# Reordering of stages in the gated-delta recurrence schedule: key/value turning, the full-width spread of the inverse, and the output gate

A Trainium2 kernel in raw Bass, reviewed for correctness before it was run.

## The reference

~~~python
import math
import jax, jax.numpy as jnp
from jax import lax
import numpy as np
D_MODEL = 1024
BATCH = 1
SEQ = 1024
DEPTH = 1
N_META = 16
D_MIX = D_MODEL
EPS = 1e-6
N_ATTN_HEADS = 8
ATTN_HEAD_DIM = 64
D_ATTN = N_ATTN_HEADS * ATTN_HEAD_DIM
Q_RANK = 256
KV_RANK = 128
N_IDX_HEADS = 4
IDX_DIM = 64
TOPK_MAX = 256
Q_BLOCK = 128
N_REL_BUCKETS = 32
REL_MAX_DIST = 128
N_GDN_HEADS = 4
GDN_HEAD_DIM = 128
D_GDN = N_GDN_HEADS * GDN_HEAD_DIM
CONV_WIDTH = 4
CHUNK = 64
IN_PROJ_SPLITS = (Q_RANK, KV_RANK, IDX_DIM, N_IDX_HEADS, D_ATTN, D_GDN, D_GDN, D_GDN, D_GDN, N_GDN_HEADS, N_GDN_HEADS)
D_IN_PROJ = Q_RANK + KV_RANK + IDX_DIM + N_IDX_HEADS + D_ATTN + 4 * D_GDN + 2 * N_GDN_HEADS
kernel_name = "hybrid_dsa_gdn_parallel_heads"
def _split_last(a, sizes):
    outs, start = [], 0
    for s in sizes:
        outs.append(a[..., start:start + s])
        start += s
    return outs
def _rms_norm(x, gain):
    xf = x.astype(jnp.float32)
    y = xf * lax.rsqrt(jnp.mean(xf * xf, axis=-1, keepdims=True) + EPS)
    return (y * gain.astype(jnp.float32)).astype(x.dtype)
def _l2_norm(x):
    return x * lax.rsqrt(jnp.sum(x * x, axis=-1, keepdims=True) + EPS)
def _pad_seq(a, before, after):
    widths = [(0, 0)] * a.ndim
    widths[1] = (before, after)
    return jnp.pad(a, widths)
def _t5_bucket(dist):
    n = jnp.maximum(dist, 0)
    max_exact = N_REL_BUCKETS // 2
    nf = jnp.maximum(n, 1).astype(jnp.float32)
    large = max_exact + (jnp.log(nf / max_exact) / math.log(REL_MAX_DIST / max_exact)
                         * (N_REL_BUCKETS - max_exact)).astype(jnp.int32)
    large = jnp.minimum(large, N_REL_BUCKETS - 1)
    return jnp.where(n < max_exact, n, large)
def _dsa_mixer(c_q, c_kv, k_idx, w_idx, g_cq, g_ckv, w_uq, w_ukv, w_q_idx, g_qn, g_kn, rel_table, topk):
    B, T, _ = c_q.shape
    cq = _rms_norm(c_q, g_cq)
    ckv = _rms_norm(c_kv, g_ckv)
    q = _rms_norm((cq @ w_uq).reshape(B, T, N_ATTN_HEADS, ATTN_HEAD_DIM), g_qn)
    k_lin, v = _split_last(ckv @ w_ukv, (D_ATTN, D_ATTN))
    k = _rms_norm(k_lin.reshape(B, T, N_ATTN_HEADS, ATTN_HEAD_DIM), g_kn)
    v = v.reshape(B, T, N_ATTN_HEADS, ATTN_HEAD_DIM)
    q_idx = (cq @ w_q_idx).reshape(B, T, N_IDX_HEADS, IDX_DIM)
    w_idx = w_idx * (N_IDX_HEADS ** -0.5)
    n_blk = -(-T // Q_BLOCK)
    Tp = n_blk * Q_BLOCK
    pad = Tp - T
    q_p, qi_p, wi_p = _pad_seq(q, 0, pad), _pad_seq(q_idx, 0, pad), _pad_seq(w_idx, 0, pad)
    k_p, v_p, ki_p = _pad_seq(k, 0, pad), _pad_seq(v, 0, pad), _pad_seq(k_idx, 0, pad)
    key_pos = jnp.arange(Tp, dtype=jnp.int32)
    scale = ATTN_HEAD_DIM ** -0.5
    def to_blocks(a):
        return jnp.moveaxis(a.reshape((B, n_blk, Q_BLOCK) + a.shape[2:]), 1, 0)
    def one_block(args):
        qb, qib, wb, t0 = args
        q_pos = t0 + jnp.arange(Q_BLOCK, dtype=jnp.int32)
        causal = key_pos[None, :] <= q_pos[:, None]
        idx_logits = jnp.einsum('bqhd,bsd->bqhs', qib, ki_p) * (IDX_DIM ** -0.5)
        idx_score = jnp.einsum('bqh,bqhs->bqs', wb, jax.nn.relu(idx_logits)).astype(jnp.float32)
        idx_score = jnp.where(causal[None], idx_score, -jnp.inf)
        _, sel = lax.top_k(idx_score, topk)
        valid = sel <= q_pos[None, :, None]
        kg = jax.vmap(lambda a, i: a[i])(k_p, sel)
        vg = jax.vmap(lambda a, i: a[i])(v_p, sel)
        bias = rel_table[_t5_bucket(q_pos[None, :, None] - sel)]
        logits = (jnp.einsum('bqhd,bqkhd->bqhk', qb, kg).astype(jnp.float32) * scale
                  + jnp.moveaxis(bias, -1, 2).astype(jnp.float32))
        logits = jnp.where(valid[:, :, None, :], logits, -jnp.inf)
        p = jax.nn.softmax(logits, axis=-1).astype(vg.dtype)
        return jnp.einsum('bqhk,bqkhd->bqhd', p, vg)
    t0s = jnp.arange(n_blk, dtype=jnp.int32) * Q_BLOCK
    out = lax.map(one_block, (to_blocks(q_p), to_blocks(qi_p), to_blocks(wi_p), t0s))
    return jnp.moveaxis(out, 0, 1).reshape(B, Tp, D_ATTN)[:, :T]
def _gdn_mixer(q, k, v, z, b, a, conv_w, a_log, dt_bias, g_out, n_front):
    B, T, _ = q.shape
    f32 = jnp.float32
    H, d = N_GDN_HEADS, GDN_HEAD_DIM
    qkv = jnp.concatenate([q, k, v], axis=-1).astype(f32)
    qkv = lax.conv_general_dilated(qkv, conv_w.astype(f32)[:, None, :], window_strides=(1,),
                                   padding=[(CONV_WIDTH - 1, 0)], dimension_numbers=('NWC', 'WIO', 'NWC'),
                                   feature_group_count=3 * D_GDN)
    qkv = jax.nn.silu(qkv)
    qc, kc, vc = _split_last(qkv, (D_GDN, D_GDN, D_GDN))
    qc = _l2_norm(qc.reshape(B, T, H, d)) * (d ** -0.5)
    kc = _l2_norm(kc.reshape(B, T, H, d))
    vc = vc.reshape(B, T, H, d)
    beta = jax.nn.sigmoid(b.astype(f32))
    g = -jnp.exp(a_log.astype(f32)) * jax.nn.softplus(a.astype(f32) + dt_bias.astype(f32))
    qc, kc, vc, beta, g = (_pad_seq(t, n_front, 0) for t in (qc, kc, vc, beta, g))
    Tc = T + n_front
    N = Tc // CHUNK
    def chunks4(t):
        return t.reshape(B, N, CHUNK, H, d).transpose(0, 3, 1, 2, 4)
    def chunks3(t):
        return t.reshape(B, N, CHUNK, H).transpose(0, 3, 1, 2)
    qc, kc, vc = chunks4(qc), chunks4(kc), chunks4(vc)
    beta, g = chunks3(beta), chunks3(g)
    decay = jnp.cumsum(g, axis=-1)
    tri = jnp.tril(jnp.ones((CHUNK, CHUNK), dtype=bool))
    strict = jnp.tril(jnp.ones((CHUNK, CHUNK), dtype=bool), -1)
    gamma = jnp.exp(jnp.where(tri, decay[..., :, None] - decay[..., None, :], -jnp.inf))
    kb = kc * beta[..., None]
    amat = jnp.eye(CHUNK, dtype=f32) + jnp.where(strict, jnp.einsum('bhncd,bhnsd->bhncs', kb, kc) * gamma, 0.0)
    u = lax.linalg.triangular_solve(amat, vc * beta[..., None], left_side=True, lower=True, unit_diagonal=True)
    w = lax.linalg.triangular_solve(amat, kb * jnp.exp(decay)[..., None], left_side=True, lower=True,
                                    unit_diagonal=True)
    aqk = jnp.where(tri, jnp.einsum('bhncd,bhnsd->bhncs', qc, kc) * gamma, 0.0)
    q_dec = qc * jnp.exp(decay)[..., None]
    k_dec = kc * jnp.exp(decay[..., -1:] - decay)[..., None]
    chunk_decay = jnp.exp(decay[..., -1])
    def step(S, xs):
        u_i, w_i, qd_i, kd_i, aqk_i, cd_i = xs
        v_new = u_i - jnp.einsum('bhcd,bhde->bhce', w_i, S)
        o = jnp.einsum('bhcd,bhde->bhce', qd_i, S) + jnp.einsum('bhcs,bhse->bhce', aqk_i, v_new)
        S = S * cd_i[..., None, None] + jnp.einsum('bhcd,bhce->bhde', kd_i, v_new)
        return S, o
    xs = tuple(jnp.moveaxis(t, 2, 0) for t in (u, w, q_dec, k_dec, aqk, chunk_decay))
    S0 = jnp.zeros((B, H, d, d), f32)
    _, o = lax.scan(step, S0, xs)
    o = o.transpose(1, 0, 3, 2, 4).reshape(B, Tc, H, d)[:, n_front:]
    o = _rms_norm(o, g_out) * jax.nn.silu(z.astype(f32).reshape(B, T, H, d))
    return o.reshape(B, T, D_GDN)
def _hybrid_layer(h, norm_gain, w_in, cq_norm_gain, ckv_norm_gain, w_uq, w_ukv, w_q_idx, q_norm_gain,
                  k_norm_gain, conv_w, a_log, dt_bias, gdn_norm_gain, w_out, rel_table, topk):
    hn = _rms_norm(h, norm_gain)
    proj = hn @ w_in
    (c_q, c_kv, k_idx, w_idx, z_attn, q_g, k_g, v_g, z_g, b_g, a_g) = _split_last(proj, IN_PROJ_SPLITS)
    o_attn = _dsa_mixer(c_q, c_kv, k_idx, w_idx, cq_norm_gain, ckv_norm_gain, w_uq, w_ukv, w_q_idx,
                        q_norm_gain, k_norm_gain, rel_table, topk) * jax.nn.silu(z_attn)
    o_gdn = _gdn_mixer(q_g, k_g, v_g, z_g, b_g, a_g, conv_w, a_log, dt_bias, gdn_norm_gain,
                       (-N_META) % CHUNK).astype(h.dtype)
    y = jnp.concatenate([o_attn.astype(h.dtype), o_gdn], axis=-1) @ w_out
    return h + y
def setup_inputs(seed: int = 0) -> dict:
    key = jax.random.key(seed)
    ks = jax.random.split(key, 20)
    nrm = jax.random.normal
    x = nrm(ks[0], (BATCH, SEQ, D_MODEL), jnp.float32)
    meta_tokens = nrm(ks[1], (N_META, D_MODEL), jnp.float32)
    rel_bias_table = 0.5 * nrm(ks[2], (N_REL_BUCKETS, N_ATTN_HEADS), jnp.float32)
    norm_gain = 1.0 + 0.02 * nrm(ks[3], (DEPTH, D_MODEL), jnp.float32)
    w_in = nrm(ks[4], (DEPTH, D_MODEL, D_IN_PROJ), jnp.float32) * D_MODEL ** -0.5
    cq_norm_gain = 1.0 + 0.02 * nrm(ks[5], (DEPTH, Q_RANK), jnp.float32)
    ckv_norm_gain = 1.0 + 0.02 * nrm(ks[6], (DEPTH, KV_RANK), jnp.float32)
    w_uq = nrm(ks[7], (DEPTH, Q_RANK, D_ATTN), jnp.float32) * Q_RANK ** -0.5
    w_ukv = nrm(ks[8], (DEPTH, KV_RANK, 2 * D_ATTN), jnp.float32) * KV_RANK ** -0.5
    w_q_idx = nrm(ks[9], (DEPTH, Q_RANK, N_IDX_HEADS * IDX_DIM), jnp.float32) * Q_RANK ** -0.5
    q_norm_gain = 1.0 + 0.02 * nrm(ks[10], (DEPTH, ATTN_HEAD_DIM), jnp.float32)
    k_norm_gain = 1.0 + 0.02 * nrm(ks[11], (DEPTH, ATTN_HEAD_DIM), jnp.float32)
    conv_w = nrm(ks[12], (DEPTH, CONV_WIDTH, 3 * D_GDN), jnp.float32) * CONV_WIDTH ** -0.5
    a_log = jnp.log(jax.random.uniform(ks[13], (DEPTH, N_GDN_HEADS), jnp.float32, minval=1.0, maxval=16.0))
    dt = jnp.exp(jax.random.uniform(ks[14], (DEPTH, N_GDN_HEADS), jnp.float32,
                                    minval=math.log(1e-3), maxval=math.log(1e-1)))
    dt_bias = dt + jnp.log(-jnp.expm1(-dt))
    gdn_norm_gain = 1.0 + 0.02 * nrm(ks[15], (DEPTH, GDN_HEAD_DIM), jnp.float32)
    w_out = nrm(ks[16], (DEPTH, D_MIX, D_MODEL), jnp.float32) * D_MIX ** -0.5
    return {"x": x, "meta_tokens": meta_tokens, "rel_bias_table": rel_bias_table, "norm_gain": norm_gain,
            "w_in": w_in, "cq_norm_gain": cq_norm_gain, "ckv_norm_gain": ckv_norm_gain, "w_uq": w_uq,
            "w_ukv": w_ukv, "w_q_idx": w_q_idx, "q_norm_gain": q_norm_gain, "k_norm_gain": k_norm_gain,
            "conv_w": conv_w, "a_log": a_log, "dt_bias": dt_bias, "gdn_norm_gain": gdn_norm_gain,
            "w_out": w_out}
def reference(x, meta_tokens, rel_bias_table, norm_gain, w_in, cq_norm_gain, ckv_norm_gain, w_uq, w_ukv,
              w_q_idx, q_norm_gain, k_norm_gain, conv_w, a_log, dt_bias, gdn_norm_gain, w_out):
    B, S, _ = x.shape
    topk = min(TOPK_MAX, S // 4)
    meta = jnp.broadcast_to(meta_tokens[None].astype(x.dtype), (B, N_META, D_MODEL))
    h = jnp.concatenate([meta, x], axis=1)
    for l in range(DEPTH):
        h = _hybrid_layer(h, norm_gain[l], w_in[l], cq_norm_gain[l], ckv_norm_gain[l], w_uq[l], w_ukv[l],
                          w_q_idx[l], q_norm_gain[l], k_norm_gain[l], conv_w[l], a_log[l], dt_bias[l],
                          gdn_norm_gain[l], w_out[l], rel_bias_table, topk)
    return h[:, N_META:]
_drawn_inputs = setup_inputs
def setup_inputs(seed=0):
    import zlib
    import numpy as np
    out = dict(_drawn_inputs(seed))
    spreads = {}
    factors = {'rel_bias_table': 3.254,
     'norm_gain': 4.288,
     'cq_norm_gain': 8.0,
     'ckv_norm_gain': 8.0,
     'q_norm_gain': 8.0,
     'k_norm_gain': 8.0,
     'gdn_norm_gain': 7.46}
    for name, (base, spread) in spreads.items():
        noise = np.random.default_rng([zlib.crc32(name.encode()), seed]).standard_normal(out[name].shape)
        drawn = base * np.exp(spread * noise) if base else spread * noise
        out[name] = __import__('jax').numpy.asarray(drawn.astype(out[name].dtype))
    for name, factor in factors.items():
        out[name] = (out[name] * factor).astype(out[name].dtype)
    return out
~~~

## The kernel before

This version passed the check below.

Parts that the change does not touch are left out, as marked.

~~~python
import math
from contextlib import ExitStack
import concourse.bass as bass
import numpy as np
from concourse import mybir
F32 = mybir.dt.float32
BF16 = mybir.dt.bfloat16
I32 = mybir.dt.int32
ALU = mybir.AluOpType
ACT = mybir.ActivationFunctionType
AX = mybir.AxisListType
D, SEQ, META, EPS = 1024, 1024, 16, 1e-6
T = META + SEQ
HA, DA = 8, 64
HG, DG = 4, 128
HI = 4
TOPK = 256
CONV = 4
NB = SEQ // 128
NT = NB + 1
ROWS = [META] + [128] * NB
OFF = [0] + [META + 128 * i for i in range(NB)]
KEYS = [META + 128 * (i + 1) for i in range(NB)]
SC0 = [sum(KEYS[:i]) for i in range(NB + 1)]
KD = D // 128
NA = 460
CHUNKS = [[(0, 272), (272, 656), (656, 1040)]] * 11 + [[(0, 448), (448, 848), (848, 1040)]]
FILL = -1.0e30
LOWEST = -3.0e38
MASKED = -1.5e38
TOPBITS = 32
N_REL = 32
N_R = 6
SKEW = 383
def rel_onehot():
    dist = np.arange(SKEW, dtype=np.int32)[::-1] - 127
    n = np.maximum(dist, 0)
    nf = np.maximum(n, 1).astype(np.float32)
    large = 16 + (np.log(nf / 16) / math.log(128 / 16) * 16).astype(np.int32)
    bucket = np.where(n < 16, n, np.minimum(large, 31))
    out = np.zeros((N_REL, SKEW), np.float32)
    out[bucket, np.arange(SKEW)] += 1.0
    out[N_REL - 1, :] -= 1.0
    return out
LEVELS = [2, 4, 8, 16, 32, 64]
PACE = 8
def levels(t):
    return LEVELS[:3] if t == 0 else LEVELS
def pre_list(t):
    return ["nat", "kk", "cc"] + [f"{c}{l}" for l in levels(t) for c in "xy"]
JOIN = 12
FIRST = [0, 2] + [JOIN + PACE * k for k in range(NT - 2)]
RECUR = [JOIN + 3, JOIN + 6] + [FIRST[t] + len(pre_list(t)) for t in range(2, NT)]
REC_0 = [(["v"], []), (["os"], []), (["ks"], [])]
REC_AT = [(["v"], []), ([], ["os"]), (["p0"], []), (["g", "p1"], []), (["p2"], ["yt", "ks"]), (["c", "p3"], []),
          (["p4", "p5", "f0"], []), (["p6", "p7", "f1"], [])]
LAST_TILE, BEFORE = NT - 1, NT - 2
RUN_DOWN = [[(LAST_TILE, "x64"), (BEFORE, "p4")], [(LAST_TILE, "y64"), (BEFORE, "p5"), (BEFORE, "f0")],
            [(LAST_TILE, "v"), (BEFORE, "p6")], [(LAST_TILE, "os"), (BEFORE, "p7"), (BEFORE, "f1")],
            [(LAST_TILE, "g"), (LAST_TILE, "p0")], [(LAST_TILE, "yt"), (LAST_TILE, "p1"), (LAST_TILE, "c")]] + [
            [(LAST_TILE, stage)] for stage in ("p2", "p3", "p4", "p5", "f0", "p6", "p7", "f1")]
def stage_at(t, slot):
    k = slot - FIRST[t]
    if t == 0 and k >= 2:
        k = k - 2 if k >= 4 else -1
    stages = pre_list(t)
    return stages[k] if 0 <= k < len(stages) else None
def slot_list():
    slots = []
    for slot in range(FIRST[LAST_TILE] + pre_list(LAST_TILE).index("x64")):
        order = []
        def pre(t):
            stage = stage_at(t, slot)
            if stage:
                order.extend((t, name) for name in (["rb"] if stage == "nat" and t in (0, 2) else []) + [stage])
        def rec(part):
            for t in range(NT):
                k, plan = slot - RECUR[t], REC_AT if t else REC_0
                if 0 <= k < len(plan):
                    for stage in plan[k][part]:
                        if stage == "ks":
                            order.extend([(t + 1, stage)] if t + 1 < NT else [])
                        else:
                            order.append((t, stage))
        older = [t for t in range(NT) if t < 2 or slot - FIRST[t] >= PACE]
        for t in older:
            pre(t)
        rec(0)
        for t in range(NT):
            if t not in older:
                pre(t)
        rec(1)
        order.extend((t, "rb") for t in [1, *range(3, NT)] if FIRST[t] == slot + 1)
        slots.append(order)
    return slots + RUN_DOWN
def pe_steps(t, stage):
    return {"nat": ["kn", "vn"], "os": ["o"] * (t > 0) + ["s"] * (t < NT - 1), "p5": ["out0"], "p7": ["out"],
            "f0": [], "f1": [], "c": [], "g": [], "rb": []}.get(stage, [] if stage[0] == "p" else [stage])
def dve_steps(t, stage):
    if stage[0] == "y" and stage != "yt":
        l = int(stage[1:])
        if l <= 16:
            return [f"tc{l}", f"ttc{l}", f"ttf{l}"] + ["tf16"] * (l == 16)
        return ["tfa", "tfb", "ttfa", "ttf32"] if l == 32 else ["ttf64"]
    return {"nat": ["kdec", "bv"], "rb": ["ga", "gq"], "ks": ["u0", "u1", "u2", "u"],
            "kk": ["at", "aq"], "cc": ["t1", "tc1", "ttc1", "ttf1"], "v": ["vnew"],
            "os": (["s0", "s1", "s2", "s"] if t else ["s"]) if t < NT - 1 else [], "g": ["y0", "y1", "y2", "y"],
            "f0": ["out0"], "f1": ["out"]}.get(stage, [])
def act_steps(t, stage):
    if stage[0] == "x":
        return [stage]
    return {"rb": [f"{g}{h}" for g in ("ga", "gq") for h in range(4)] + (["eq"] if t else []), "c": ["yt"],
            "os": ["so0", "so1", "so2", "so3", "ln", "ro"] if t else []}.get(stage, [])
def pool_steps(t, stage):
    ls = levels(t)
    if stage == "kk":
        return [f"m{l}" for l in ls[:2]]
    if stage[0] == "x":
        k = ls.index(int(stage[1:])) + 2
        return [f"m{ls[k]}"] if k < len(ls) else []
    return {"rb": ["qd"], "v": ["zg"]}.get(stage, []) if t else []
class Steps:
    def __init__(self, order, steps):
        self.value = {}
        for t, stage in order:
            for name in steps(t, stage):
                assert (t, name) not in self.value
                self.value[t, name] = len(self.value) + 1
    def __call__(self, t, name):
        return self.value[t, name]
def hybrid(nc, x, meta, rel, norm_gain, w_in, g_cq, g_ckv, w_uq, w_ukv, w_qi, g_qn, g_kn, conv_w, a_log,
           dt_bias, g_gdn, w_out, onehot, out):
    ctx = ExitStack()
    with ctx:
        def sb(name, shape, dt=F32):
            return ctx.enter_context(nc.sbuf_tensor(name, shape, dt))
        def sem(name):
            return ctx.enter_context(nc.semaphore(name))
        areaH = sb("areaH", [128, KD * T])
        areaW = sb("areaW", [128, 2 * KD * 512])
        areaC = sb("areaC", [128, 12 * (CONV - 1 + T)])
        areaQ = sb("areaQ", [128, 4 * SEQ + 4 * T + NT * 512])
        scores = sb("scores", [128, SC0[NB]])
        tmp = sb("tmp", [128, 2 * T])
        staging = sb("staging", [128, T])
        zst = staging[:, 0:1024].rearrange("p (s n) -> p s n", s=2)
        junk = sb("junk", [128, T], BF16)
        class Area:
            def __init__(self, ap):
                self.ap, self.at = ap, 0
            def take(self, *shape):
                n = int(np.prod(shape))
                v = self.ap[:, self.at:self.at + n]
                self.at += n
                assert self.at <= self.ap.shape[1], (self.at, self.ap.shape)
                if len(shape) == 2:
                    v = v.rearrange("p (a b) -> p a b", a=shape[0])
# ... lines 158 to 173 left out
        PADT = CONV - 1 + T
# ... lines 175 to 178 left out
        R = areaQ[:, 0:N_R * T].rearrange("p (r t) -> p r t", r=N_R)
        a = Area(areaH)
        L = a.take(6, T)
# ... lines 182 to 199 left out
        def blocks(free, n):
            return [free.pop(0).rearrange("p (h t) -> p h t", h=HG) for _ in range(n)]
        kdec, bv, TTf, aq = (blocks(early, 2) + blocks(middle, 1) + blocks(late, 1) for _ in range(4))
        qd = blocks(late, 1) + blocks(early, 1) + blocks(middle, 1) + blocks(late, 1)
        AT, ATm0, ATm1, Tf, Xf = (blocks(early, 2) for _ in range(5))
        rowb = areaH[:, 6 * T:6 * T + 2048].rearrange("p (s c h t) -> p s c h t", s=2, c=2, h=HG)
        ATm = [ATm0, ATm1]
        compact = [early.pop(0) for _ in range(2)]
        TTc, Tc, Xc = ([b[:, 128 * j:128 * j + 128].rearrange("p (h t) -> p h t", h=HG) for b in compact]
                       for j in range(3))
        vnew, S = blocks(middle, 2)
# ... lines 211 to 255 left out
        ps = ctx.enter_context(nc.psum_tensor("ps", [128, 8, 512], F32))
        pf = ps[:, :, :].rearrange("p b n -> p (b n)")
        row_d = nc.dram_tensor("bias_row_scratch", [HA, SKEW], F32).ap()
        skew_d = nc.dram_tensor("skew_scratch", [HA, 128 * SKEW], F32).ap()
        za_d = nc.dram_tensor("gate_a_scratch", [NB, 128, 4, 128], F32).ap()
        zg_d = nc.dram_tensor("gate_g_scratch", [SEQ, 512], F32).ap()
        rv_d = nc.dram_tensor("row_factor_scratch", [2 * NT * 4, 128], F32).ap()
        oa_d = nc.dram_tensor("attn_scratch", [NB, 128, 512], F32).ap()
# ... lines 264 to 292 left out
        SLOTS = slot_list()
        REST = [entry for slot in SLOTS[JOIN + 3:] for entry in slot]
        ORDER = [entry for slot in SLOTS for entry in slot]
        PE, DV, AC, PO = (Steps(ORDER, f) for f in (pe_steps, dve_steps, act_steps, pool_steps))
        N_CONST, N_DCONST, N_PAR = 22, 3, 16 * 12
# ... lines 298 to 307 left out
        NP = HA * NB // 2
        HP = HA // 2
        LAG = 2
# ... lines 311 to 313 left out
        BLOCK = [4, 7, 6, 5, 3, 2, 1, 0]
        FULL = HP * BLOCK.index(NB - 1)
        GRP = [(p, tiles) for p in range(NP) for tiles in tiles_of(BLOCK[p // HP])]
        G0 = [sum(len(tiles_of(BLOCK[q // HP])) for q in range(p)) for p in range(NP + 1)]
        SQ_TILES = [(0, 4), (4, 7), (7, 9)]
        SQ = [(g, n) for g in range(2) for n in range(3)]
        SQP = 4
        EARLY = HP * (NB - 3)
# ... lines 322 to 348 left out
        RING = ring_steps()
        FLAT = [e for now in RING for e in now]
        AT_RING = {e[:2]: c for c, e in enumerate(FLAT)}
# ... lines 352 to 354 left out
        NARROW = sum(len(now) for now in RING[:EARLY + 3])
# ... lines 356 to 383 left out
        GROUPS = [None, zc, zc + 2048, zc + 512, zc + 1024, zc + 1536]
        WFREE = {2: (s_pA, NT), 3: (s_z, NB), 4: (s_z, 2 * NB), 5: (s_ch, 12)}
        CONV_POOL = 10
# ... lines 387 to 392 left out
        GATES = [(0,)] + [(2 * t - 1, 2 * t) for t in range(1, 7)] + [(13,), (14,), (15,)]
        QBANK = [1, 3, 5, 7]
        NQ = HI // 2 * (NB - 1)
        def index_at(p, par):
            return 2048 * (p % 2) + 1024 * par
        LAST = NB - 1
        TAIL, ROOM = KEYS[LAST] - 1024, KEYS[LAST - 1]
        assert NP + LAG + 1 - EARLY == JOIN + 3
        G_ABS, G_GG, G_DEC = 5, 8, 9
        G_CB, G_ALL = 14, 16
        ctx.enter_context(nc.allow_non_contiguous_dma(reason="gains and conv taps, a few KB, go one to a partition"))
        block = ctx.enter_context(nc.Block())
        @block.sync
        def _(sp):
# ... lines 407 to 463 left out
            def load_rows(t):
                if t >= 2:
                    sp.wait_ge(g_dve, DV(t - 2, "gq"))
                    if t > 2:
                        sp.wait_ge(g_act, AC(t - 2, "eq"))
# ... lines 469 to 501 left out
            def store(t):
                u = t - 1
                if t == NT - 1:
                    sp.wait_ge(g_dve, DV(t, "out0"))
                    sp.dma_start(out[0, 128 * u:128 * u + 128, 0:512], xres[u % 2][:, 0:512]).then_inc(s_out[u % 2], 16)
                    sp.wait_ge(g_dve, DV(t, "out"))
                    sp.dma_start(out[0, 128 * u:128 * u + 128, 512:D], xres[u % 2][:, 512:D]).then_inc(s_out[u % 2], 16)
                    return
                sp.wait_ge(g_dve, DV(t, "out"))
                sp.dma_start(out[0, 128 * u:128 * u + 128, :], xres[u % 2]).then_inc(s_out[u % 2], 16)
            for t in range(1, NT):
# ... lines 513 to 526 left out
        def _(pool):
# ... lines 528 to 601 left out
            def recurrent(entries):
                for t, stage in entries:
                    if stage == "rb" and t:
                        pool.wait_ge(g_act, AC(t, "eq"))
                        q = qd[t % 4]
                        nc.gpsimd.tensor_tensor(q, q, conv[:, 0:4, 3 + OFF[t]:3 + OFF[t] + 128],
                                                ALU.mult).then_inc(g_pool, 1)
                    if stage == "kk":
                        pool.wait_ge(g_dve, DV(t, "at"))
                        if t >= 2:
                            pool.wait_ge(g_pe, PE(t - 2, f"x{levels(t - 2)[-1]}"))
                        mask(t, 0)
                        mask(t, 1)
                    if stage[0] == "x":
                        k = levels(t).index(int(stage[1:]))
                        if k + 2 < len(levels(t)):
                            pool.wait_ge(g_pe, PE(t, stage))
                            mask(t, k + 2)
                    if stage == "v" and t:
                        u = t - 1
                        pool.wait_ge(s_zg[u % 2], 16 * (u // 2 + 1))
                        z4 = zG[u % 2].rearrange("p (h d) -> p h d", h=HG)
                        nc.gpsimd.tensor_tensor(z4, z4, all_heads(ggd, 128), ALU.mult).then_inc(g_pool, 1)
            for p in range(NP):
# ... lines 626 to 642 left out
                if p > EARLY:
                    recurrent(SLOTS[p - EARLY - 1])
            for slot in SLOTS[NP - EARLY - 1:JOIN + 3]:
                recurrent(slot)
            recurrent(REST)
        @block.scalar
        def _(act):
            A = nc.scalar.activation
# ... lines 651 to 714 left out
            for n in range(HI * (NB - 1)):
# ... lines 716 to 721 left out
                if n == 7:
                    query(3)
                if n // HI == LAST - 2 and n % 2:
                    relu_rest(n % HI // 2)
            def norm_kq(t):
# ... lines 727 to 772 left out
            for m in range(11):
                for j in range(3):
                    conv_in(m, j)
                    if j == 1 and m:
                        conv_out(m - 1)
                if m == 0:
# ... lines 779 to 809 left out
            def recurrent(entries):
                for t, stage in entries:
                    n, s_, r_ = ROWS[t], t % 2, t % 4
                    b0, b1 = level_banks(t)
                    if stage == "rb":
                        for name, buf in (("ga", AT[s_]), ("gq", aq[r_])):
                            act.wait_ge(g_dve, DV(t, name))
                            for h in range(HG):
                                A(buf[0:n, h, 0:n], buf[0:n, h, 0:n], ACT.Exp, bias=cb[0:n, t, h:h + 1]).then_inc(g_act, 1)
# ... lines 819 to 829 left out
                    if stage == "c":
                        act.wait_ge(g_pe, PE(t, "yt"))
                        nc.scalar.copy(yT, heads(5)).then_inc(g_act, 1)
                    if stage == "os" and t:
                        act.wait_ge(g_pe, PE(t, "o"))
                        if t > 1:
                            act.wait_ge(g_dve, DV(t - 1, "y"))
                        for h in range(HG):
                            A(junk[:, 128 * h:128 * h + 128], ps[:, 5, 128 * h:128 * h + 128], ACT.Square,
# ... lines 839 to 873 left out
        def _(dve):
            V = nc.vector
# ... lines 876 to 957 left out
            for n in range(HI * (NB - 1)):
# ... lines 959 to 970 left out
                if n == 5:
                    dve.wait_ge(s_gp, 1)
                    p1 = ps[:, 1, 0:8 * NT].rearrange("p (c t h) -> p c t h", c=2, h=4)
                    V.tensor_copy(dec, p1[:, 0])
                    glink(V.tensor_copy(tot, p1[:, 1]))
                    assert g[0] == G_DEC, g
            NI = NB - 1
# ... lines 978 to 1066 left out
            def read_ring(what, k):
# ... lines 1068 to 1070 left out
                if what == "turn":
                    dve.wait_ge(s_o, slot_free(k))
                    copy_group(V.tensor_copy, k).then_inc(s_rd, 1)
                elif what == "ssqT":
                    g, (lo, hi) = SQ[k][0], SQ_TILES[k % 3]
                    per_tile = bank.rearrange("p (t h r) -> p t h r", t=4, r=32)[:, :, :, 0]
# ... lines 1077 to 1079 left out
                    V.tensor_copy(ssq[:, full:hi, 4 * g:4 * g + 4], per_tile[:, full - lo:hi - lo]).then_inc(s_rd, 1)
                elif what == "rows":
                    V.tensor_copy(sums[0:2 * NT * 4, 0:128], bank[0:2 * NT * 4, 0:128]).then_inc(s_rd, 1)
                elif what == "meta":
                    V.tensor_copy(Lm.rearrange("p (g r) t -> p g r t", r=2)[:, :, k, :],
                                  bank[:, 0:HP * META].rearrange("p (g t) -> p g t", g=HP)).then_inc(s_rd, 1)
# ... lines 1086 to 1100 left out
            bd32 = masks[:, 6, :].rearrange("p (b t) -> p b t", b=4).unsqueeze(1).broadcast_to([128, HG, 4, 32])
            def spread(dst, src):
                return V.tensor_tensor(dst.rearrange("p h (b t) -> p h b t", b=4),
                                       src.unsqueeze(2).broadcast_to([128, HG, 4, 32]), bd32, ALU.mult)
            def norm_keys(t):
                n, s_, r_ = ROWS[t], t % 2, t % 4
                dve.wait_ge(g_pe, PE(t, "kn"))
                V.tensor_tensor(kdec[r_][0:n], bank(place(t)[0])[0:n], per_head(skd[0:n, t], n), ALU.mult).then_inc(g_dve, 1)
                dve.wait_ge(g_pe, PE(t, "vn"))
                V.tensor_tensor(bv[r_][0:n], bank(place(t)[1])[0:n], per_head(beta[0:n, t], n), ALU.mult).then_inc(g_dve, 1)
            def exponents(t):
                n, s_, r_ = ROWS[t], t % 2, t % 4
                dve.wait_ge(s_rvl[s_], 32 * (t // 2 + 1))
                if t >= 2:
                    dve.wait_ge(g_pool, PO(t - 2, f"m{levels(t - 2)[-1]}"))
                if t >= 4:
                    dve.wait_ge(g_pe, PE(t - 4, "s"))
                V.tensor_tensor(AT[s_][0:n, :, 0:n], rowb[0:n, s_, 0, :, 0:n], all_heads(maskS[0:n, 0:n], n, n),
                                ALU.add).then_inc(g_dve, 1)
                V.tensor_tensor(aq[r_][0:n, :, 0:n], rowb[0:n, s_, 1, :, 0:n], all_heads(maskI[0:n, 0:n], n, n),
                                ALU.add).then_inc(g_dve, 1)
            def corrected(t):
                r_ = t % 4
                dve.wait_ge(g_pe, PE(t, "ks"))
                for h in range(HG):
                    V.scalar_tensor_tensor(bv[r_][:, h, :], bank(4)[:, h, :], skbe[:, t, h:h + 1], bv[r_][:, h, :],
                                           ALU.mult, ALU.add).then_inc(g_dve, 1)
            def products(t):
                n, s_, r_ = ROWS[t], t % 2, t % 4
                kk = pf[0:n, 512 * place(t)[0]:512 * place(t)[0] + 1024].rearrange("p (h g t) -> p h g t", h=HG, g=2)
                at, q = AT[s_], aq[r_]
                dve.wait_ge(g_pe, PE(t, "kk"))
                dve.wait_ge(g_act, AC(t, "gq3"))
                V.tensor_tensor(at[0:n, :, 0:n], kk[:, :, 1, 0:n], at[0:n, :, 0:n], ALU.mult).then_inc(g_dve, 1)
                V.tensor_tensor(q[0:n, :, 0:n], kk[:, :, 0, 0:n], q[0:n, :, 0:n], ALU.mult).then_inc(g_dve, 1)
            def base(t):
                s_, r_ = t % 2, t % 4
                b0, b1 = level_banks(t)
                blocks_ = ps[:, b0, 0:128].rearrange("p (h t) -> p h t", h=HG)
                dve.wait_ge(g_pe, PE(t, "cc"))
                V.tensor_tensor(blocks_, blocks_, all_heads(negc1, 128, 32), ALU.mult).then_inc(g_dve, 1)
                dve.wait_ge(g_dve, DV(t, "t1"))
                V.tensor_tensor(TTc[s_], blocks_, all_heads(ic, 128, 32), ALU.add).then_inc(g_dve, 1)
                dve.wait_ge(g_dve, DV(t, "tc1"))
                V.transpose(flat(Tc[s_]), flat(TTc[s_])).then_inc(g_dve, 1)
                spread(TTf[r_], TTc[s_]).then_inc(g_dve, 1)
            def merge(t, l):
                s_, r_ = t % 2, t % 4
                b0, b1 = level_banks(t)
                dve.wait_ge(g_pe, PE(t, f"y{l}"))
                if l <= 16:
                    V.tensor_tensor(Tc[s_], Tc[s_], ps[:, b1, 0:128].rearrange("p (h t) -> p h t", h=HG),
                                    ALU.subtract).then_inc(g_dve, 1)
                    dve.wait_ge(g_dve, DV(t, f"tc{l}"))
                    V.transpose(flat(TTc[s_]), flat(Tc[s_])).then_inc(g_dve, 1)
                    dve.wait_ge(g_dve, DV(t, f"ttc{l}"))
                    spread(TTf[r_], TTc[s_]).then_inc(g_dve, 1)
                    if l == 16:
                        spread(Tf[s_], Tc[s_]).then_inc(g_dve, 1)
                else:
                    if l == 32:
                        for q in (1, 3):
                            new, old = slice(32 * q, 32 * q + 32), slice(32 * q - 32, 32 * q)
                            V.tensor_tensor(Tf[s_][new, :, old], Tf[s_][new, :, old],
                                            ps[new, 2 * s_, 0:128].rearrange("p (h t) -> p h t", h=HG),
                                            ALU.subtract).then_inc(g_dve, 1)
                        for q in (1, 3):
                            new, old = slice(32 * q, 32 * q + 32), slice(32 * q - 32, 32 * q)
                            V.tensor_tensor(TTf[r_][old, :, new], TTf[r_][old, :, new],
                                            ps[old, 2 * s_ + 1, 0:128].rearrange("p (h t) -> p h t", h=HG),
                                            ALU.subtract).then_inc(g_dve, 1)
                    else:
                        V.tensor_tensor(TTf[r_][0:64, :, 64:128], TTf[r_][0:64, :, 64:128],
                                        ps[0:64, 2 * s_ + 1, 0:256].rearrange("p (h t) -> p h t", h=HG),
                                        ALU.subtract).then_inc(g_dve, 1)
            def state(t):
                dve.wait_ge(g_pe, PE(t, "s"))
                if t == 0:
                    V.tensor_copy(S, bank(4)).then_inc(g_dve, 1)
                    return
                for h in range(HG):
                    V.scalar_tensor_tensor(S[:, h, :], S[:, h, :], cd[:, t, h:h + 1], bank(4)[:, h, :], ALU.mult,
                                           ALU.add).then_inc(g_dve, 1)
            def gate_tile(t):
                u = t - 1
                dve.wait_ge(g_act, AC(t, "ro"))
                dve.wait_ge(g_pool, PO(t, "zg"))
                if u >= 2:
                    dve.wait_ge(g_pe, PE(t - 2, "yt"))
                for h in range(HG):
                    V.scalar_tensor_tensor(ygdn[u % 2][:, 128 * h:128 * h + 128], bank(5)[:, h, :],
                                           ro[:, h:h + 1], zG[u % 2][:, 128 * h:128 * h + 128], ALU.mult,
                                           ALU.mult).then_inc(g_dve, 1)
            def recurrent(entries):
                for t, stage in entries:
                    u = t - 1
                    if stage == "nat":
                        norm_keys(t)
                    elif stage == "rb":
                        exponents(t)
                    elif stage == "kk":
                        products(t)
                    elif stage == "cc":
                        base(t)
                    elif stage == "ks":
                        corrected(t)
                    elif stage == "v":
                        dve.wait_ge(g_pe, PE(t, "v"))
                        V.tensor_copy(vnew[0:ROWS[t]], bank(4)[0:ROWS[t]]).then_inc(g_dve, 1)
                    elif stage == "os" and t < NT - 1:
                        state(t)
                    elif stage == "g":
                        gate_tile(t)
                    elif stage[0] == "y" and stage != "yt":
                        merge(t, int(stage[1:]))
                    elif stage in ("f0", "f1"):
                        half_ = int(stage[1])
                        part = slice(512 * half_, 512 * half_ + 512)
                        dve.wait_ge(g_pe, PE(t, "out" if half_ else "out0"))
                        dve.wait_ge(s_xr[u % 2], 16 * (u // 2 + 1))
                        V.tensor_tensor(xres[u % 2][:, part], ps[:, 6 + half_, :], xres[u % 2][:, part],
                                        ALU.add).then_inc(g_dve, 1)
            for step in range(NP + LAG + 1):
                ops = logit_ops(step) if step < NP else []
                if ops:
                    dve.wait_ge(s_S, step + 1)
                    if step >= 3:
                        dve.wait_ge(s_ring, AT_RING["turn", G0[step - 2] - 1] + 1)
                if step == FULL:
                    read_ring("meta", 0)
                    read_ring("meta", 1)
                    dve.wait_ge(s_rd, ring_read(AT_RING["meta", 1])[1])
                if LAG <= step < NP and (step - LAG) % HP == HP - 1 or step == NP:
                    i = (step - LAG) // HP
                    dve.wait_ge(s_P, HA * (i + 1))
                    V.reciprocal(rinv[:, i % 2, :], rs[:, HA * i:HA * i + HA]).then_inc(s_ri, 1)
                for op in ops:
                    logits(*op)
                if step > LAG + 1 and (step - LAG - 1) % HP == HP - 1:
                    gate_block((step - LAG - 1) // HP)
                for what, k, who in RING[step]:
                    if who == "D" and what != "meta":
                        read_ring(what, k)
                if step == EARLY:
                    dve.wait_ge(s_o, G0[EARLY - HP])
                    glink(V.memset(AT[0], 0.0))
                    assert g[0] == G_ALL, g
                if step >= EARLY:
                    recurrent(SLOTS[step - EARLY])
                if step == SQP + len(SQ) + 2:
                    dve.wait_ge(s_ga, 4)
                    glink(V.scalar_tensor_tensor(rv1, ssq[:, :, 4:8], -0.5, dec, ALU.mult, ALU.add))
                    glink(V.tensor_tensor(rv1, rv1, lnb, ALU.add))
                    V.scalar_tensor_tensor(rv2, ssq[:, :, 0:4], -0.5, dec, ALU.mult, ALU.add)
                    glink(V.scalar_tensor_tensor(cb, ssq[:, :, 4:8], -0.5, dec, ALU.mult, ALU.subtract))
                    glink(V.tensor_scalar(rv2, rv2, -0.5 * math.log(DG), None, ALU.add))
                    glink(V.tensor_tensor(t2[:, :, 0:4], cb, tot, ALU.add))
# ... lines 1258 to 1263 left out
        def _(pe):
# ... lines 1265 to 1453 left out
            def weigh(k):
                p, tiles = GRP[k]
                i, g = p // HP, p % HP
                if i and k == G0[HP * i]:
                    pe.wait_ge(s_on, i)
                pe.wait_ge(*ring_read(AT_RING["turn", k]))
# ... lines 1460 to 1496 left out
            def recurrent(entries):
                for t, stage in entries:
                    n, s_, r_, u = ROWS[t], t % 2, t % 4, t - 1
                    cols = slice(3 + OFF[t], 3 + OFF[t] + n)
                    b0, b1 = place(t) if stage in ("nat", "kk") else level_banks(t)
                    if stage == "nat":
                        if t == 1:
                            pe.wait_ge(g_dve, DV(0, "aq"))
                        if t == 2:
                            pe.wait_ge(s_red, 2 * NP)
                        if t >= 2:
                            pe.wait_ge(g_dve, DV(t - 2, f"ttf{levels(t - 2)[-1]}"))
                        for b, g in ((b0, 1), (b1, 2)):
                            for h in range(HG):
                                ins = turn(ps[0:n, b, 128 * h:128 * h + 128], conv4[:, g, h, cols], ident)
                            ins.then_inc(g_pe, 1)
                    elif stage == "kk":
                        pe.wait_ge(g_dve, DV(t, "bv"))
                        for h in range(HG):
                            o = pf[0:n, 512 * b0 + 256 * h:512 * b0 + 256 * h + 256]
                            ins = mm(o.rearrange("p (g t) -> p g t", g=2)[:, :, 0:n], conv4[:, 1, h, cols],
                                     conv4[:, 0:2, h, cols], start=True, stop=True)
                        ins.then_inc(g_pe, 1)
                    elif stage == "cc":
                        pe.wait_ge(g_dve, DV(t, "aq"))
                        for b in range(4):
                            rows = slice(32 * b, 32 * b + 32)
                            ins = mm(ps[rows, b0, 0:128].rearrange("p (h t) -> p h t", h=HG), ident[:, rows],
                                     AT[s_][:, :, rows], start=True, stop=True)
                        ins.then_inc(g_pe, 1)
                    elif stage[0] == "x":
                        l = int(stage[1:])
                        k = levels(t).index(l)
                        pe.wait_ge(g_pool, PO(t, f"m{l}"))
                        pe.wait_ge(g_dve, DV(t, {2: "ttc1", 64: "tfb"}.get(l, f"tc{l // 2}")))
                        for h in range(HG):
                            if l <= 32:
                                for b in range(4):
                                    rows = slice(32 * b, 32 * b + 32)
                                    ins = mm(ps[rows, b0, 32 * h:32 * h + 32], ATm[k % 2][s_][:, h, rows], Tc[s_][:, h, :],
                                             start=True, stop=True)
                            else:
                                ins = mm(ps[64:128, b0, 64 * h:64 * h + 64], ATm[k % 2][s_][:, h, 64:128], Tf[s_][:, h, 0:64],
                                         start=True, stop=True)
                        ins.then_inc(g_pe, 1)
                    elif stage[0] == "y" and stage != "yt":
                        l = int(stage[1:])
                        pe.wait_ge(g_act, AC(t, f"x{l}"))
                        pe.wait_ge(g_dve, DV(t, f"ttf{l // 2}"))
                        for h in range(HG):
                            if l <= 16:
# ... lines 1548 to 1562 left out
                        ins.then_inc(g_pe, 1)
                    elif stage == "ks":
                        pe.wait_ge(g_dve, DV(t - 1, "s"))
                        for h in range(HG):
                            ins = mm(col(4, h), conv4[:, 1, h, cols], S[:, h, :], start=True, stop=True)
                        ins.then_inc(g_pe, 1)
                    elif stage == "v":
                        pe.wait_ge(g_dve, DV(t, f"ttf{levels(t)[-1]}"))
                        pe.wait_ge(g_dve, DV(t, "u" if t else "bv"))
                        if t == 0:
                            pe.wait_ge(s_on, NB)
                        for h in range(HG):
                            ins = mm(ps[0:n, 4, 128 * h:128 * h + 128], TTf[r_][0:n, h, 0:n], bv[r_][0:n, h, :],
                                     start=True, stop=True)
                        ins.then_inc(g_pe, 1)
                    elif stage == "os":
                        pe.wait_ge(g_dve, DV(t, "vnew"))
                        if t:
                            pe.wait_ge(g_pool, PO(t, "qd"))
                            if t > 1:
                                pe.wait_ge(g_act, AC(t - 1, "yt"))
                            for h in range(HG):
                                mm(col(5, h), qd[r_][:, h, :], S[:, h, :], start=True, stop=False)
                                ins = mm(col(5, h), aq[r_][:, h, :], vnew[:, h, :], start=False, stop=True)
                            ins.then_inc(g_pe, 1)
                        for h in range(HG if t < NT - 1 else 0):
                            ins = mm(col(4, h), kdec[r_][0:n, h, :], vnew[0:n, h, :], start=True, stop=True)
                        if t < NT - 1:
                            ins.then_inc(g_pe, 1)
                    elif stage == "yt":
                        pe.wait_ge(g_dve, DV(t, "y"))
                        for j in range(4):
                            ins = turn(ps[:, 5, 128 * j:128 * j + 128], ygdn[u % 2][:, 128 * j:128 * j + 128], ident)
                        ins.then_inc(g_pe, 1)
                    elif stage[0] == "p":
                        if stage == "p0":
                            if t == 1:
                                pe.wait_ge(s_w[0], 16 * (2 + 3))
                                pe.wait_ge(s_w[1], 16 * (3 + 3))
                            pe.wait_ge(s_yc[u % 2], 16 * (u // 2 + 1))
                            if t > 1:
                                pe.wait_ge(g_dve, DV(t - 1, "out0"))
                        if stage == "p2" and t > 1:
                            pe.wait_ge(g_dve, DV(t - 1, "out"))
                        if stage == "p4":
                            pe.wait_ge(g_act, AC(t, "yt"))
                        q = int(stage[1])
                        part, half_ = q // 4, q // 2 % 2
# ... lines 1611 to 1615 left out
            for step in range(NP + LAG + 1):
# ... lines 1617 to 1624 left out
                for what, k, _ in RING[step]:
                    if what == "ssqT":
                        turn_sums(k)
                    elif what == "ssq":
                        sum_squares(k)
                    elif what == "rows":
                        turn_rows()
                    elif what == "turn":
                        turn_group(k)
                    elif what == "scale":
                        scale_rows(k)
                if step >= EARLY:
                    recurrent(SLOTS[step - EARLY])
            recurrent(REST)
_INS = ["x", "meta_tokens", "rel_bias_table", "norm_gain", "w_in", "cq_norm_gain", "ckv_norm_gain", "w_uq", "w_ukv",
        "w_q_idx", "q_norm_gain", "k_norm_gain", "conv_w", "a_log", "dt_bias", "gdn_norm_gain", "w_out", "onehot"]
def kernel(**inputs):
# ... lines 1642 to 1646 left out
    for name in _INS:
        arr = np.ascontiguousarray(inputs[name])
        arrays[f"in_{name}"] = arr
        args.append(nc.dram_tensor(f"in_{name}", arr.shape, mybir.dt.from_np(arr.dtype), kind="ExternalInput").ap())
    y = nc.dram_tensor("y", (1, SEQ, D), F32, kind="ExternalOutput").ap()
# ... lines 1652 to 1655 left out
~~~

## The change

The change shortens what the PE and VectorE wait for in the steady-state recurrence. For tiles after the third, the key/value transposes (`nat`) move to the front of their slot, so that the PE has work ready at once. The block-diagonal spread into `Tf`, needed only from level 32 on, leaves the level-16 merge and becomes its own stage `d`, placed later in the same slot. The output gate `g` moves behind the younger tile's work, because its consumer `yt` comes only in the next slot.

~~~diff
--- before.py
+++ after.py
@@ -51,9 +51,9 @@
 JOIN = 12
 FIRST = [0, 2] + [JOIN + PACE * k for k in range(NT - 2)]
 RECUR = [JOIN + 3, JOIN + 6] + [FIRST[t] + len(pre_list(t)) for t in range(2, NT)]
 REC_0 = [(["v"], []), (["os"], []), (["ks"], [])]
-REC_AT = [(["v"], []), ([], ["os"]), (["p0"], []), (["g", "p1"], []), (["p2"], ["yt", "ks"]), (["c", "p3"], []),
+REC_AT = [(["v"], []), ([], ["os"]), (["p0"], []), (["p1"], ["g"]), (["p2"], ["yt", "ks"]), (["c", "p3"], []),
           (["p4", "p5", "f0"], []), (["p6", "p7", "f1"], [])]
 LAST_TILE, BEFORE = NT - 1, NT - 2
 RUN_DOWN = [[(LAST_TILE, "x64"), (BEFORE, "p4")], [(LAST_TILE, "y64"), (BEFORE, "p5"), (BEFORE, "f0")],
             [(LAST_TILE, "v"), (BEFORE, "p6")], [(LAST_TILE, "os"), (BEFORE, "p7"), (BEFORE, "f1")],
@@ -82,28 +82,31 @@
                             order.extend([(t + 1, stage)] if t + 1 < NT else [])
                         else:
                             order.append((t, stage))
         older = [t for t in range(NT) if t < 2 or slot - FIRST[t] >= PACE]
-        for t in older:
+        newer = [t for t in range(NT) if t not in older]
+        turned = [t for t in newer if t > 2 and stage_at(t, slot) == "nat"]
+        for t in turned + older:
             pre(t)
         rec(0)
-        for t in range(NT):
-            if t not in older:
+        for t in newer:
+            if t not in turned:
                 pre(t)
+        order.extend((t, "d") for t in older if stage_at(t, slot) == "y16")
         rec(1)
         order.extend((t, "rb") for t in [1, *range(3, NT)] if FIRST[t] == slot + 1)
         slots.append(order)
     return slots + RUN_DOWN
 def pe_steps(t, stage):
     return {"nat": ["kn", "vn"], "os": ["o"] * (t > 0) + ["s"] * (t < NT - 1), "p5": ["out0"], "p7": ["out"],
-            "f0": [], "f1": [], "c": [], "g": [], "rb": []}.get(stage, [] if stage[0] == "p" else [stage])
+            "f0": [], "f1": [], "c": [], "d": [], "g": [], "rb": []}.get(stage, [] if stage[0] == "p" else [stage])
 def dve_steps(t, stage):
     if stage[0] == "y" and stage != "yt":
         l = int(stage[1:])
         if l <= 16:
-            return [f"tc{l}", f"ttc{l}", f"ttf{l}"] + ["tf16"] * (l == 16)
+            return [f"tc{l}", f"ttc{l}", f"ttf{l}"]
         return ["tfa", "tfb", "ttfa", "ttf32"] if l == 32 else ["ttf64"]
-    return {"nat": ["kdec", "bv"], "rb": ["ga", "gq"], "ks": ["u0", "u1", "u2", "u"],
+    return {"nat": ["kdec", "bv"], "d": ["tf16"], "rb": ["ga", "gq"], "ks": ["u0", "u1", "u2", "u"],
             "kk": ["at", "aq"], "cc": ["t1", "tc1", "ttc1", "ttf1"], "v": ["vnew"],
             "os": (["s0", "s1", "s2", "s"] if t else ["s"]) if t < NT - 1 else [], "g": ["y0", "y1", "y2", "y"],
             "f0": ["out0"], "f1": ["out"]}.get(stage, [])
 def act_steps(t, stage):
@@ -1154,12 +1157,11 @@
                     dve.wait_ge(g_dve, DV(t, f"tc{l}"))
                     V.transpose(flat(TTc[s_]), flat(Tc[s_])).then_inc(g_dve, 1)
                     dve.wait_ge(g_dve, DV(t, f"ttc{l}"))
                     spread(TTf[r_], TTc[s_]).then_inc(g_dve, 1)
-                    if l == 16:
-                        spread(Tf[s_], Tc[s_]).then_inc(g_dve, 1)
                 else:
                     if l == 32:
+                        dve.wait_ge(g_dve, DV(t, "tf16"))
                         for q in (1, 3):
                             new, old = slice(32 * q, 32 * q + 32), slice(32 * q - 32, 32 * q)
                             V.tensor_tensor(Tf[s_][new, :, old], Tf[s_][new, :, old],
                                             ps[new, 2 * s_, 0:128].rearrange("p (h t) -> p h t", h=HG),
@@ -1201,8 +1203,10 @@
                     elif stage == "kk":
                         products(t)
                     elif stage == "cc":
                         base(t)
+                    elif stage == "d":
+                        spread(Tf[t % 2], Tc[t % 2]).then_inc(g_dve, 1)
                     elif stage == "ks":
                         corrected(t)
                     elif stage == "v":
                         dve.wait_ge(g_pe, PE(t, "v"))
~~~

## The check

The check is the build for the chip, then a run in the instruction-level simulator with its race detector on. The run must end, and the outputs must be finite and agree with the reference within bounds. The ways it can end:

A. it passes
B. a data race: two accesses to the same memory (SBUF, PSUM or DRAM) that nothing orders, a PSUM bank conflict among them
C. a semaphore race: a wait that different increments can meet, or an increment or clear that is not ordered with a wait and can change what the wait sees
D. deadlock or hang: instructions wait on each other for ever, whether the build finds the cycle, the simulator stops, or the run times out
E. NaN or inf turns up in an output or on the way
F. wrong values: finite, but they differ from the reference by more than the check allows
G. a read of memory that was never written or still holds another tile's data, or an access out of bounds
H. the build refuses the kernel: no space, an operand or instruction that the hardware rules do not allow, or a check of the builder such as low-precision accumulation
I. the chip stops the program with an error

## The review, before the run

**Generated counts.** Every `g_pe`, `g_dve`, `g_act` and `g_pool` target comes from `ORDER`, so each stage's emitted increments must match its step list.
- `y2` to `y16` now list `tc`, `ttc`, `ttf`, and `merge` emits three increments.
- `d` lists `tf16`, and its branch emits one.
- `pe_steps` gets `"d": []`; without it the default would have added a step the PE never emits. The ACT and Pool lists return `[]` for `d`, and no shown branch of those engines or the PE matches it.

**Is `d` scheduled exactly once per tile?** `y16` has index 10 in `pre_list`. For t≥2 that is slot FIRST+10, past `PACE` = 8, so the tile is in `older`. Tile 1 is always `older`, with `y16` at slot 12. Tile 8 has it at slot 70, below the 73 generated slots, so `RUN_DOWN` needs no entry. Tile 0 stops at level 8 and never asks for `tf16`.

**`Tf`.**
- `d` reads `Tc`. The wait on `tc16` stands earlier in the same DVE stream, before the transpose.
- The stages now between `y16` and `d` are `cc` of the next tile, or `rb`/`nat` of tile 2 in slot 12. `cc` writes the other parity's `Tc`; `rb` and `nat` do not touch it.
- The next writer of `Tf` is level 32, two slots later, with the new `dve.wait_ge(g_dve, DV(t, "tf16"))`.
- The PE reads `Tf` in `x64`, which waits on `tfb`, a later count than `tf16`.
- The old reader, `x64` of tile t-2, precedes `y16` of t in PE order, and DVE has waited on that `y16`.
- The visible `y32` wait is on `ttf16`. That preceded `tf16` in the old count too, so `y32` never depended on this spread.

**Gate.** For t≥2, k=3 is slot FIRST[t]+18: DVE runs `y16(t+1)`, `cc(t+2)`, `d(t+1)`, `g(t)`. For tile 1 it is slot 21, behind `kk(3)`. Neither needs `y(t)`, so no cycle arises. `yt` waits on `DV(t, "y")` one slot later, before overwriting bank 5. ACT's next `os` waits on `DV(t-1, "y")` before replacing `ro`. `ygdn` reuse keeps `PE(t - 2, "yt")`.

**Early `nat`.** `turned` holds t≥3 only, so slots 20, 28, … 60. The `rb` for these tiles is still at the end of the previous slot. The main loop skips `turned`, so nothing is emitted twice.
- PE `nat(t)` waits on `ttf64(t-2)`, issued at FIRST[t]-2 for t≥4 and in slot 16 for t = 3. That covers the DVE reads of the parity's banks. ACT's `x64` read is covered through `y64`.
- New PE order for t≥4 is `nat(t)`, `y8(t-1)`, `os(t-2)`. DVE follows with `kdec`, `bv`, the level-8 merge, then the state. Both orders agree, so there is no deadlock.
- `kdec[r_]` and `bv[r_]` were last read by `os` and `v` of tile t-4, at least 12 slots back in PE order (tile 0's `os` at 16 against 28). The wait on `kn` covers both.
- `kk` still waits on `bv` before it overwrites the two banks DVE reads.

**Least trust: `nat(3)` in slot 20.** It now runs ahead of `p0(1)`, which waits on `s_w` and `s_yc`. `kdec[3]` and `bv[3]` come from `late` memory whose earlier owner is not shown. If a DMA read of that memory had been ordered only through `p0(1)`, an edge would be lost. Against this, `aq[3]` is also `late`, and `exponents(3)` writes it in slot 19, before `p0(1)` in either version. Attention on the PE is finished by slot 15, and `v(0)` there waits for `s_on` at `NB`.

**Rest.** ACT and Pool orders are unchanged. Shapes, dtypes, operand partitions and arithmetic are identical. The Trainium skill's VectorE page warns that the pipeline drain does not make a same-engine read-after-write safe. The two pairs this change separates, `tc16`→`tf16` and `tf16`→`tfa`, both have semaphore waits.

A 86%, B 6%, C 1%, D 3%, E 0.5%, F 1.5%, G 1%, H 0.5%, I 0.5%.

Forecast: A.

## The result

The version passed the check. It also gave the right result on a Trainium2 chip.

## An earlier try

An earlier version of this change failed with a data race:

~~~text
RaceCondition: Single-core race (core 0)
READ(areaH) without proper synchronization with prior op WRITE(areaH) which is DVE instruction #912, but this READ is only synchronized with DVE instructions through #906.
Prior Instruction I-4123 : DVE TensorTensor out=[dt.float32@areaH_set+3648:[[8320, 128], [1, 512]]] in=[dt.float32@scores_set+1984:[[4736, 128], [32, 4], [0, 4], [1, 32]], dt.bfloat16@masks_set+768:[[896, 128], [0, 4], [1, 128]]] op=AluOpType.mult  update:S[gdn_dve]++1
Current Instruction I-4125 : DVE TensorTensor wait:S[gdn_pe]>=53 out=[dt.float32@areaH_set+269888:[[8320, 32], [128, 4], [1, 32]]] in=[dt.float32@areaH_set+269888:[[8320, 32], [128, 4], [1, 32]], dt.float32@ps_set+131072:[[4096, 32], [1, 128]]] op=AluOpType.subtract  update:S[gdn_dve]++1
~~~

From that version to this one:

~~~diff
--- before.py
+++ after.py
@@ -85,20 +85,20 @@
         older = [t for t in range(NT) if t < 2 or slot - FIRST[t] >= PACE]
         newer = [t for t in range(NT) if t not in older]
         turned = [t for t in newer if t > 2 and stage_at(t, slot) == "nat"]
         for t in turned + older:
             pre(t)
         rec(0)
         for t in newer:
             if t not in turned:
                 pre(t)
+        order.extend((t, "d") for t in older if stage_at(t, slot) == "y16")
         rec(1)
-        order.extend((t, "d") for t in older if stage_at(t, slot) == "y16")
         order.extend((t, "rb") for t in [1, *range(3, NT)] if FIRST[t] == slot + 1)
         slots.append(order)
     return slots + RUN_DOWN
 def pe_steps(t, stage):
     return {"nat": ["kn", "vn"], "os": ["o"] * (t > 0) + ["s"] * (t < NT - 1), "p5": ["out0"], "p7": ["out"],
             "f0": [], "f1": [], "c": [], "d": [], "g": [], "rb": []}.get(stage, [] if stage[0] == "p" else [stage])
 def dve_steps(t, stage):
     if stage[0] == "y" and stage != "yt":
         l = int(stage[1:])
@@ -1154,18 +1154,19 @@
                 if l <= 16:
                     V.tensor_tensor(Tc[s_], Tc[s_], ps[:, b1, 0:128].rearrange("p (h t) -> p h t", h=HG),
                                     ALU.subtract).then_inc(g_dve, 1)
                     dve.wait_ge(g_dve, DV(t, f"tc{l}"))
                     V.transpose(flat(TTc[s_]), flat(Tc[s_])).then_inc(g_dve, 1)
                     dve.wait_ge(g_dve, DV(t, f"ttc{l}"))
                     spread(TTf[r_], TTc[s_]).then_inc(g_dve, 1)
                 else:
                     if l == 32:
+                        dve.wait_ge(g_dve, DV(t, "tf16"))
                         for q in (1, 3):
                             new, old = slice(32 * q, 32 * q + 32), slice(32 * q - 32, 32 * q)
                             V.tensor_tensor(Tf[s_][new, :, old], Tf[s_][new, :, old],
                                             ps[new, 2 * s_, 0:128].rearrange("p (h t) -> p h t", h=HG),
                                             ALU.subtract).then_inc(g_dve, 1)
                         for q in (1, 3):
                             new, old = slice(32 * q, 32 * q + 32), slice(32 * q - 32, 32 * q)
                             V.tensor_tensor(TTf[r_][old, :, new], TTf[r_][old, :, new],
                                             ps[old, 2 * s_ + 1, 0:128].rearrange("p (h t) -> p h t", h=HG),
~~~

## Which parts matter

Each of these was run through the same check:

- the change without its part at lines 55 to 55 (from `REC_AT = [(["v"], []), ([], ["os"]), (["p0"], []), (["g", "p1"], []), `) of the kernel before: passed the check
- the change without its part at lines 1158 to 1162 (from `if l == 16:`) of the kernel before: produced NaN or inf ("NonfiniteError: dt.float32@areaQ_set+11328:[[12864, 128], [1, 128]]_acted has 4864 nonfinite elements, 29.6875%")
- the change without its part at lines 1205 to 1205 (from `elif stage == "ks":`) of the kernel before: deadlocked ("DeadlockException: Deadlock detected! / simulate(): machine quiescent with 70 timeline(s) still parked — deadlock: /   core 0 I-205: parked on SemWait { wait: SyncWait { sync_type: semaphore, id: 189, ant_name: Some("gdn_dve"), wait_mode: sem_ge_imm, wait_value: Some(76), wait_reg: None }, receive_overhead_ns: 0 }")

## Why

The change moves work inside queues whose waits are counts. It holds because each moved stage still has a wait of its own or a later count behind it.

**`Tf`, from `tf16` to `tfa`.** This is the place the earlier try got wrong. Both are VectorE instructions, so queue order alone does not count as ordering. The passing version has `dve.wait_ge(g_dve, DV(t, "tf16"))` before the level-32 subtraction.

The reported reader waits for `S[gdn_pe]>=53`. Counting PE steps in `ORDER`, 53 is `y32` of tile 2, in slot 24. In the earlier try, VectorE ended slot 22 with `ttc1(3)`, `ttf1(3)`, the four `ks` steps of tile 2, then `tf16(2)`. If `tf16(2)` is #912, then #906 is `ttc1(3)`. That is exactly what the PE's `x2` of tile 3 waits for, ahead of `y32(2)` in its queue. So `y32(2)` carried knowledge back to VectorE only up to `ttc1(3)`.

The kernel before needed no explicit wait. Its `tf16` stood directly behind `ttf16`, hence, for tiles 2 to 7, before `ttc1` of the next tile, and the wait of `x2` covered it by count. For tile 1 the wait of `kk(2)` on `bv(2)` did so, and for tile 8 the wait of `yt(7)` on `y(7)`. Moving the spread behind `cc` lost the cover through `x2`.

The final version also puts `d` before `rec(1)`. From tile 3 on, `tf16(t)` then precedes `y(t-1)`, for which the PE's `yt(t-1)` waits before `y32(t)`. Tile 2 gets nothing from this: `g(1)` is in slot 21, and `ttc1(3)` still comes before `tf16(2)`. By this count the wait is the needed repair and the move alone would not do. The move without the wait was not run.

**The gate.** With line 55 put back, the kernel passes. There `y(t-1)` precedes `tf16(t)` again, so the cover through `yt` is gone and the explicit wait carries the ordering. The new place of `g` is not needed for correctness.

**Counts.** `d` must emit exactly one increment, and `merge` three at level 16.
- Without the hunk at 1158 to 1162, the old spread stays next to `d` and the new wait is missing. From `y16` of tile 1 on, `g_dve` runs one ahead, and one more with each later tile. Waits are met early, and the run gave NaN or inf. Which wait let the bad value through is not settled.
- Without the branch at 1205, `tf16` is counted but never emitted. By count, `tf16(1)` is 46 and `t1(2)` is 53. In `base(2)`, slot 14, VectorE has made only 52 increments once it has issued `t1`. It then stops at `dve.wait_ge(g_dve, DV(t, "t1"))`, waiting for an increment that only VectorE itself could make. The printed waiter wants 76, which is `gq(3)`, at the end of slot 19 and so later in the VectorE stream. That value fits `sp.wait_ge(g_dve, DV(t - 2, "gq"))` in `load_rows(5)`. The sync queue thus waits for VectorE, which is already stuck; it is not the cause.

**Early `nat`.** The PE still waits for the last `ttf` of tile t-2 before it turns new keys into the banks. VectorE waits for `kn` and `vn`, and `kk` waits for `bv`. PE and VectorE walk the same `ORDER`. Undoing this move alone was not run.

**Not settled.** The evidence does not show what covered tile 1 in the earlier try, where the printed race is at tile 2. The layouts in lines left out are vouched for only by the passing runs.

## On a chip

A simulator pass leaves open whether every order holds under the chip's own timing; this version also gave the right result on a Trainium2 chip, which supports it but tries only the timing of that run. The Trainium skill's page "VectorE: DVE Perf Modes" reports stale same-engine reads on trn2 between two consecutive VectorE ops with no semaphore between them, which a semaphore or one intervening VectorE op removed in those measurements. In the earlier try `tf16(2)` and `tfa(2)` are next to each other in the VectorE order; in this version other VectorE steps lie between. Whether the chip would give a wrong value without the wait on `tf16` is not shown. The earlier try on a chip: not run.

## The review in hindsight

The forecast was right. The deciding step was under `Tf`: the next writer is level 32, "with the new `dve.wait_ge(g_dve, DV(t, "tf16"))`", together with the closing remark that the pairs the change separates "both have semaphore waits". The earlier try, which had neither this line nor the new place of `d`, raced; by the count above, the line is what repairs tile 2. The count of three increments in `merge` and one in `d` was the other necessary check, and both runs that upset it failed.

One gap, not an error, is in the weighing. The review says "`y32` never depended on this spread", which is true of the wait the PE makes, but it did not ask what had ordered `tf16` before `tfa` in the old kernel. The answer is in the code: for tiles 2 to 7 the old `tf16` came before `ttc1` of the next tile, and `x2` waits for `ttc1`. Moving the spread behind `cc` removed that cover, so by this count tile 2 needs the new wait. The review instead put its least trust in `nat(3)`, where no run shows a fault. The danger that the earlier try hit is a pair the review named in its closing remark and rightly found covered; what it left unsaid is that the old cover had gone.

## What to carry to other kernels

When an instruction moves to a later place in a queue that is synchronised by counts, list the waits on larger counts that used to cover it, and check which of them now come too early. Such cover can differ from tile to tile, so work out the first and last tiles apart from the steady state. A write and a later read that are both on VectorE still need a wait that reaches the write, or an explicit drain between them. Where a table predicts the semaphore values, each stage must emit exactly its listed increments: here one too many per tile, with the new wait also missing, gave NaN or inf, and one too few gave a deadlock.
